# A change to a kernel

A Trainium2 kernel in raw Bass for eight cores. Each change is traced through the code before it is run; then its result is given, and at the end why.

## The inputs

From the reference program:

~~~python
D_MODEL = 2048
BATCH = 4
SEQ = 2048
DEPTH = 1
D_MIX = D_MODEL
ATTN_WIDTH = D_MIX // 2
GMLP_WIDTH = D_MIX - ATTN_WIDTH
ATTN_HEAD_DIM = 128
N_ATTN_HEADS = ATTN_WIDTH // ATTN_HEAD_DIM
DIFF_HALF = ATTN_HEAD_DIM // 2
ROPE_DIM = DIFF_HALF // 4
ROPE_THETA = 500000.0
N_GMLP_HEADS = 8
GMLP_HEAD_DIM = GMLP_WIDTH // N_GMLP_HEADS
CHUNK = 128
Q_BLOCK = 128
QK_WIDTH = N_ATTN_HEADS * 2 * DIFF_HALF
IN_WIDTH = 2 * QK_WIDTH + ATTN_WIDTH + 2 * GMLP_WIDTH
D_FF = 5632
CONV_WIDTH = 3
PLE_DIM = 256
EPS = 1e-6
kernel_name = "hybrid_diffattn_gmlp_convffn_encoder"
def setup_inputs(seed: int = 0) -> dict:
    key = jax.random.key(seed)
    ks = jax.random.split(key, 24)
    f32 = jnp.float32
    nrm = lambda k, shape, s: jax.random.normal(k, shape, f32) * s
    gain = lambda k, shape: 1.0 + 0.05 * jax.random.normal(k, shape, f32)
    L = DEPTH
    x = jax.random.normal(ks[0], (BATCH, SEQ, D_MODEL), f32)
    p = jax.random.normal(ks[1], (DEPTH, BATCH, SEQ, PLE_DIM), f32)
    positions = jnp.broadcast_to(jnp.arange(SEQ, dtype=jnp.int32), (BATCH, SEQ))
    return {
        "x": x,
        "p": p,
        "positions": positions,
        "g_mix": gain(ks[2], (L, D_MODEL)),
        "w_in": nrm(ks[3], (L, D_MODEL, IN_WIDTH), D_MODEL ** -0.5),
        "lambda_q1": nrm(ks[4], (L, DIFF_HALF), 0.1),
        "lambda_k1": nrm(ks[5], (L, DIFF_HALF), 0.1),
        "lambda_q2": nrm(ks[6], (L, DIFF_HALF), 0.1),
        "lambda_k2": nrm(ks[7], (L, DIFF_HALF), 0.1),
        "g_subln": gain(ks[8], (L, ATTN_HEAD_DIM)),
        "gmlp_ln_g": gain(ks[9], (L, GMLP_WIDTH)),
        "gmlp_ln_b": nrm(ks[10], (L, GMLP_WIDTH), 0.02),
        "w_spatial": nrm(ks[11], (L, N_GMLP_HEADS, CHUNK, CHUNK), CHUNK ** -0.5),
        "b_spatial": gain(ks[12], (L, N_GMLP_HEADS, CHUNK)),
        "w_out": nrm(ks[13], (L, D_MIX, D_MODEL), D_MIX ** -0.5),
        "g_ffn": gain(ks[14], (L, D_MODEL)),
        "w_up": nrm(ks[15], (L, D_MODEL, 2 * D_FF), D_MODEL ** -0.5),
        "conv_w": nrm(ks[16], (L, CONV_WIDTH, 2 * D_FF), CONV_WIDTH ** -0.5),
        "conv_b": nrm(ks[17], (L, 2 * D_FF), 0.02),
        "w_down": nrm(ks[18], (L, D_FF, D_MODEL), D_FF ** -0.5),
        "g_ple": gain(ks[19], (L, D_MODEL)),
        "w_ple_gate": nrm(ks[20], (L, D_MODEL, D_MODEL), D_MODEL ** -0.5),
        "w_ple_up": nrm(ks[21], (L, PLE_DIM, D_MODEL), PLE_DIM ** -0.5),
        "g_final": gain(ks[22], (D_MODEL,)),
    }
~~~

## The kernel

This version passes the check below. Parts that the changes do not touch are left out, as marked.

~~~python
import itertools
import math
from contextlib import ExitStack
import numpy as np
import concourse.bass as bass
import concourse.mybir as mybir
from concourse.bass_utils import run_bass_kernel_spmd
F32 = mybir.dt.float32
BF16 = mybir.dt.bfloat16
I32 = mybir.dt.int32
AF = mybir.ActivationFunctionType
ALU = mybir.AluOpType
AX = mybir.AxisListType
D = 2048
S = 2048
NOWN = 1024
DFF = 5632
EPS = 1e-6
TWO_PI = 2.0 * math.pi
NB = 342
BLK = ((0, 342), (342, 342), (684, 342))
NT = 1026
GROUPS = ((0, 15), (15, 15), (30, 14))
OJ = list(range(8, 16)) + list(range(8))
class Sig:
    def __init__(self, sem, known):
        self.sem, self.known, self.n, self.value = sem, known, 0, {}
    def mark(self, key=None, by=1):
        self.n += by
        if key is not None:
            assert key not in self.value, key
            self.value[key] = self.n
        return self.sem, by
    def at(self, key):
        return self.sem, 1 if self.known is None else self.known[key]
def build_nc():
    known = build(None)[1]
    return build(known)[0]
def build(known):
    nc = bass.Bass("TRN2", target_bir_lowering=False, dynamic_dma_scratch_size=4096)
    def din(name, shape, dt=F32):
        return nc.dram_tensor(name, list(shape), dt, kind="ExternalInput").ap()
# ... lines 43 to 65 left out
    y_d = nc.dram_tensor("y", [16, 128, NOWN], F32, kind="ExternalOutput").ap()
    TOTAL = 225000 // 4
    with ExitStack() as es:
        big = es.enter_context(nc.sbuf_tensor("big", [128, TOTAL], F32))
        ps = es.enter_context(nc.psum_tensor("ps", [128, 8, 512], F32))
        sigs = {}
        def sig(name):
            s = Sig(es.enter_context(nc.semaphore(name)), None if known is None else known["sig"][name])
            sigs[name] = s
            return s
        top = [0]
        def carve(nbytes):
            o = top[0]
            top[0] += (nbytes + 31) // 32 * 32
            assert top[0] <= TOTAL * 4, top[0]
            return o
# ... lines 82 to 105 left out
        ZW = carve(6 * 4096)
        ZT = carve(2 * 4128)
        ZR = carve(4128)
        ZRO = carve(4128)
        ZS = carve(3 * 2080)
# ... lines 111 to 122 left out
        ZQ = carve(1376)
# ... lines 124 to 132 left out
        XS = [V(Z4 + i * 4096, F32, 1024) for i in range(4)]
        SQ = [V(Z6 + i * 4096, F32, 1024) for i in range(2)]
        ACC = [V(Z6 + 8192 + i * 4096, F32, 1024) for i in range(2)]
        TC = V(ZT, F32, 1032)
        TS = V(ZT + 4128, F32, 1032)
        rown = V(ZR, F32, 1032)
        roth = V(ZRO, F32, 1024)
        KS = [V(ZS + i * 2080, BF16, 1040) for i in range(3)]
        KB = [V(ZS + i * 1040, BF16, 512) for i in range(6)]
        RT = [V(Z6 + 8256 + i * 2048, F32, 512) for i in range(4)]
        TO = [V(Z4 + i * 4096, F32, 1024) for i in range(2)]
# ... lines 144 to 152 left out
        SPT = [ut[0][:, 0:512], ut[1][:, 0:512]]
# ... lines 154 to 156 left out
        RQ = [V(ZRO + 640, F32, 342), V(ZRO + 2016, F32, 342)]
        ZH = [Z1 + 4104 * j + 2736 for j in range(8)]
        Pb = [V(o, BF16, 2, NB) for o in [ZT + i * 1368 for i in range(6)] + [ZS + 4104] + ZH[0:5]]
        NP = len(Pb)
        XO = V(ZS, F32, 2, NB)
        OO = V(ZS + 2736, F32, NB)
        qz = [V(o, BF16, 2, NB) for o in (ZRO + 2052, carve(1376))]
        RM = V(ZR + 2 * 1368, F32, NB)
        LA = V(ZR, F32, 2, NB)
        S3 = [[V(ZRO + i * 684, BF16, NB) for i in range(3)], [V(o, BF16, NB) for o in (ZH[5], ZH[5] + 684, ZH[6])]]
        RS = V(ZH[7], F32, NB)
        hsq = V(ZQ, F32, NB)
        h = V(Z1, F32, 16, NT)
        ZE = Z1 + 65664
# ... lines 171 to 179 left out
        hac3 = ta[0]
# ... lines 181 to 185 left out
        sqc = [V(ZT + i * 4128, F32, 512) for i in range(2)]
        def b3(ap):
            return ap[:, 0:3 * NB].rearrange("p (a b) -> p a b", a=3)
        def h2(j):
            return h[:, j, 0:1024].rearrange("p (a b) -> p a b", a=2)
        WK, WV, WKR, WQ, WO, WFF = 0, 6, 14, 32, 40, 88
# ... lines 192 to 199 left out
        for g, (p0, n) in enumerate(GROUPS):
            stages += [("up", p) for p in range(p0 + (1 if g else 0), p0 + n)]
            if g < 2:
                stages.append(("up", GROUPS[g + 1][0]))
            stages.append(("down", g))
        WUP, WDN = {}, {}
        for kind, p in stages:
# ... lines 207 to 213 left out
        WG = len(wsrc)
        wsrc += [wg_d[t] for t in range(16)]
        NWT = len(wsrc)
        MID = (0, 6, 1, 2, 7, 3, 4, 8, 5, 0, 9, 6, 1, 10, 2, 7, 11, 3, 4, 12, 8, 5, 0, 9, 6)
        def wslot(n):
            if n < 60:
                return n % 6
            if n < 85:
                return MID[n - 60]
            return (n - 84) % 6 if n < WG + 6 else n - WG
        WOFF = [ZW + i * 4096 for i in range(6)] + [Z3 + i * 4096 for i in range(8)] + [Z4 + 20480 + i * 4096 for i in range(2)]
        def wt(n, a=16, b=128):
            return V(WOFF[wslot(n)], BF16, a, b)
        w_in = [sig("weight_slot%d" % i) for i in range(16)]
        w_done = {}
        x_in = [sig("x_slot%d" % i) for i in range(4)]
        c_in = {n: sig("const_" + n) for n in ("gcols", "invf", "lamv", "gsub", "lncols", "cw", "wsT", "bias", "pT", "wpu")}
        pos_in = sig("positions")
        kb_out = [sig("k_piece%d_moved" % i) for i in range(6)]
        ks_out = [sig("q_piece%d_moved" % i) for i in range(3)]
        h_in = [sig("residual%d" % i) for i in range(8)]
        hh_in = [sig("residual_halo%d" % i) for i in range(2)]
        y_out = [sig("y_stored%d" % i) for i in range(4)]
        pe_k = sig("pe_keys_and_norms")
        pe_v = sig("pe_values")
        pe_g = sig("pe_gating_and_queries")
        pe_s = sig("pe_scores")
        pe_o = sig("pe_attention_sums")
        pe_w = sig("pe_output_projection")
        pe_u = sig("pe_up")
        pe_d = sig("pe_down")
        pe_p = sig("pe_gate")
        a_x = sig("act_x")
        a_t = sig("act_tables")
        a_g = sig("act_gating")
        a_e = sig("act_exp")
        a_n = sig("act_attention_norms")
        a_h = sig("act_residual")
        a_f = sig("act_ffn")
        a_p = sig("act_gate")
        d_c = sig("dve_constants")
        d_x = sig("dve_x_and_keys")
        d_t = sig("dve_tables")
        d_g = sig("dve_gating_and_queries")
        d_n = sig("dve_attention")
        d_m = sig("dve_mixing")
        d_h = sig("dve_residual")
        d_f = sig("dve_ffn")
        d_p = sig("dve_gate")
        p_x = sig("pool_x")
        p_f = sig("pool_ffn")
        def used(n, s, key):
            w_done[n] = (s, key)
        XB = ((xgb, 0, roth, 8), (xgb, 1, roth, 12), (xga, 0, rown, 0), (xga, 1, rown, 4))
        x_src = [xo_d[bk, i] for bk in range(2) for i in range(8)] + [xa_d[bk, i] for bk in range(2) for i in range(8)]
        x_src += [xh_d[i] for i in range(2)]
        MORE = {0: (0, 1, 2, 3), 2: (4,), 3: (5,), 4: (6,), 5: (7,)}
        SQN = [(b, i) for b in range(4) for i in range(1, 8)]
        VBANK = (6, 7, 0, 1, 2, 3)
        TB = ((0, 1, 2), (3, 4, 5))
        units = [(b, hh) for b in range(3) for hh in range(8)]
        TABLE = ["pos", "ang"] + [s + str(i) for i in range(2) for s in "ABCDEFGH"]
        side = [("halo", 0), ("halo", 1)] + [(s, 0) for s in TABLE] + [("norm", 0)] + [(s, 1) for s in TABLE]
        def side_steps(n):
            a = sum(1 + (i + 1) % 2 for i in range(n))
            return side[a:] if n == 31 else side[a:a + 1 + (n + 1) % 2]
        def rope_pieces(dst, src, which, c, x0, n):
            d0 = 64 * c + 48 + 8 * which
            return dst[d0:d0 + 8, :, x0:x0 + n], src[64 * c:64 * c + 64, 0:n]
        def rest_pieces(j):
            out = []
            for ch in range(16):
                a0, a1 = max(128 * j, 48 * ch), min(128 * j + 128, 48 * ch + 48)
                if a0 < a1:
                    out.append((64 * (ch % 2) + a0 - 48 * ch, ch // 2, a0 - 128 * j, a1 - a0))
            return out
        def vbank_before(n, b):
            return max((m for m in range(n) if VBANK[m % 6] == b), default=None)
        FILL = (2, 2) + (0,) * 9 + (2, 2, 2, 2, 2, 2, 1, 2, 1, 0, 0, 2, 2, 2, 1, 1, 1, 1, 1, 1, 0)
        NSTEP = 16 * 24
        LAG = 2
# ... lines 295 to 306 left out
        for k in range(NSTEP + LAG):
            ready += [(b, j) for half in range(2) for b, j, n in fills.get((k, half), ()) if n == 15]
            if k < NSTEP and k % 16 in (2, 12) and ready:
                flush[k] = ready.pop(0)
        flush_end = ready + [(b, j) for r in rest for b, j, n in r if n == 15]
        def obank(b, j):
            return 7 if b == 0 or j < 14 else j - 14
        DB = ((6, 7), (0, 1), (2, 3), (4, 5))
# ... lines 315 to 320 left out
        GB = ((0, 384), (384, 384), (768, 256))
        def tensor_program(pe):
            def mm(out, lhsT, rhs, start, stop):
                return pe.matmul(out, lhsT=lhsT, rhs=rhs, start=start, stop=stop)
            def weight(n):
                pe.wait_ge(*w_in[wslot(n)].at(n))
# ... lines 327 to 340 left out
            def norm_sums(key, acc, n, tiles, b):
                mm(ps[:, b, 0:n], onesf, acc[:, 0:n], True, True).then_inc(*pe_k.mark(("row", key)))
                for t in range(tiles):
                    m = mm(ps[:, b + 1, t:t + 1], acc[:, t * 128:(t + 1) * 128], onesf[:, 0:1], True, True)
                m.then_inc(*pe_k.mark(("col", key)))
# ... lines 346 to 357 left out
            def value_bank(n):
                b = VBANK[n % 6]
                m = vbank_before(n, b)
                if m is not None:
                    pe.wait_ge(*a_x.at(("v", m)))
                elif b < 6:
                    pe.wait_ge(*d_x.at(("rest", b + 2, 3)))
                else:
                    pe.wait_ge(*d_x.at(("col", 3)))
                return b
            def value_mm(n, b, kc, half):
                i = n % 16
                xg, t = (xgb, i) if i < 8 else (xga, i - 8)
                return mm(ps[:, b, :], xg[:, kc, t * 128:(t + 1) * 128], wt(WV + 4 * half + kc // 4, 4, 512)[:, kc % 4, :], kc == 0, kc == 15)
            def value_side(n):
                if ("norm", 0) in side_steps(n):
                    pe.wait_ge(*d_x.at(("rest", 7, 3)))
                    pe.wait_ge(*d_x.at("halo_fold"))
                    norm_sums("halo", ACC[1], 2, 1, 4)
# ... lines 377 to 416 left out
            def own_tile(w, t, name):
                weight(w)
                for bi, (x0, n) in enumerate(BLK):
                    for kc in range(16):
                        m = mm(ps[:, TB[t % 2][bi], 0:n], wt(w)[:, kc, :], xga[:, kc, x0:x0 + n], kc == 0, kc == 15)
                m.then_inc(*pe_g.mark((name, t)))
                used(w, pe_g, (name, t))
# ... lines 424 to 464 left out
            def split_sum(weights, i, bank):
                for n in range(3):
                    m = mm(ps[:, bank, 0:NB], weights, S3[i][n], n == 0, n == 2)
                return m
# ... lines 469 to 482 left out
            def weighted(k):
# ... lines 484 to 492 left out
                if kt % 8 == 7:
# ... lines 494 to 497 left out
                    for w in range(16):
                        g = w % 4
                        m = mm(ps[32 * g:32 * g + 32, 6, 0:NB], onesb[:, 0:32], Pb[(k - 7 + w // 2) % NP][:, w % 2, :],
                               kt == 7 and w < 4, kt == 15 and w >= 12)
                    m.then_inc(*pe_o.mark(("sum", k // 8)))
            bank7 = [(a_g, ("v", 17))]
            def spatial(n):
                grp, hh = n // 8, n % 8
                pe.wait_ge(*bank7[0][0].at(bank7[0][1]))
                if n == 0:
                    pe.wait_ge(*d_g.at(("vn", 8)))
                for i in range(4):
                    m = mm(ps[:, 7, i * 128:(i + 1) * 128], gel[:, 4 * grp + i, hh * 128:(hh + 1) * 128], wsTb[:, hh, :], True, True)
                m.then_inc(*pe_o.mark(("sp", n)))
                bank7[0] = (d_m, ("sp", n))
            def spatial_halo():
                pe.wait_ge(*bank7[0][0].at(bank7[0][1]))
                for hh in range(8):
                    m = mm(ps[:, 7, 2 * hh:2 * hh + 2], gel[:, 8, hh * 128:(hh + 1) * 128], wsTb[:, hh, 0:2], True, True)
                m.then_inc(*pe_o.mark("sp_halo"))
                bank7[0] = (d_m, "sp_halo")
            def sub_norm(u):
                pe.wait_ge(*bank7[0][0].at(bank7[0][1]))
                pe.wait_ge(*d_n.at(("sq3", u)))
                split_sum(onesb, 1, 7).then_inc(*pe_o.mark(("sub", u)))
                bank7[0] = (d_n, ("rm", u))
            def row_sum(u, c):
                if c == 0:
                    pe.wait_ge(*d_n.at(("s3", u)))
                else:
                    pe.wait_ge(*a_n.at(("ln", u, 0)))
                split_sum(selw[c], 0, 6).then_inc(*pe_o.mark(("row", u, c)))
# ... lines 530 to 665 left out
            def norm_sum(bk, again, b):
                c0, n = GB[bk]
                mm(ps[:, b, 0:n], onesf, hac3[:, c0:c0 + n], True, True).then_inc(*pe_p.mark(("ss", bk, again)))
            for bk, (c0, n) in enumerate(GB):
                for j in range(16):
# ... lines 671 to 676 left out
                    else:
                        pe.wait_ge(*d_p.at(("a", g - 4)))
                    if g == 3:
                        pe.wait_ge(*d_p.at(("rstd", 0, 0)))
                    for kc in range(16):
                        if g == 0:
                            pe.wait_ge(*a_f.at(("xp", kc)))
                        m = mm(ps[:, ga, 0:n], wt(WG + j)[:, kc, :], xp[:, kc, c0:c0 + n], kc == 0, kc == 15)
                    m.then_inc(*pe_p.mark(("g", g)))
                    if g == 0:
                        pe.wait_ge(*d_f.at("sums"))
                        norm_sum(0, 0, 6)
                        norm_sum(1, 0, 7)
                        norm_sum(2, 0, 5)
                    if g >= 4:
                        pe.wait_ge(*d_p.at(("b", g - 4)))
                    if j == 3 and bk > 0:
                        pe.wait_ge(*d_p.at(("sum", bk - 1, 15)))
                        norm_sum(bk - 1, 1, 7)
                        pe.wait_ge(*d_p.at(("rstd", bk - 1, 1)))
                    if g == 0:
                        pe.wait_ge(*c_in["pT"].at(0))
                        pe.wait_ge(*c_in["wpu"].at(0))
                    elif g == 2:
                        pe.wait_ge(*d_p.at(("rstd", 2, 0)))
                    elif g == 3:
                        pe.wait_ge(*d_p.at(("rstd", 1, 0)))
                    for kc in range(2):
                        m = mm(ps[:, pb, 0:n], wpu[:, kc, j * 128:(j + 1) * 128], pTb[:, kc, c0:c0 + n], kc == 0, kc == 1)
                    m.then_inc(*pe_p.mark(("p", g)))
            c0, n = GB[2]
            pe.wait_ge(*d_p.at(("a", 44)))
            pe.wait_ge(*d_p.at(("sum", 2, 14)))
            mm(ps[:, 0, 0:n], onesf, hac3[:, c0:c0 + n], True, False)
            pe.wait_ge(*a_p.at(("sq", 47)))
            mm(ps[:, 0, 0:n], onesf, sqc[1][:, 0:n], False, True).then_inc(*pe_p.mark("last"))
        def scalar_program(ac):
            def act(out, in_, func, **kw):
                return ac.activation(out=out, in_=in_, func=func, **kw)
            def piece(blk, i):
                p = 8 * blk + i
                xg, bk = XB[blk][0], XB[blk][1]
                xs = XS[p % 4]
                ac.wait_ge(*x_in[p % 4].at(p))
                if p == 0:
# ... lines 722 to 724 left out
                if i == 0:
                    if blk >= 2:
                        ac.wait_ge(*pe_k.at(("col", blk - 2)))
                    act(ACC[blk % 2], xs, AF.Square).then_inc(*a_x.mark(("sq", blk, 0)))
                else:
                    q = SQN.index((blk, i))
                    if q >= 2:
                        ac.wait_ge(*d_x.at(("add",) + SQN[q - 2]))
                    act(SQ[q % 2], xs, AF.Square).then_inc(*a_x.mark(("sq", blk, i)))
            def norm(key, dst, n, tile, tiles):
                ac.wait_ge(*d_x.at(("row", key)))
                act(dst, dst, AF.Ln).then_inc(*a_x.mark(("row_ln", key)))
                ac.wait_ge(*a_x.at(("row_ln", key)))
                act(dst, dst, AF.Exp, scale=-0.5).then_inc(*a_x.mark(("row", key)))
                tok = rtok[:, tile:tile + tiles]
                ac.wait_ge(*d_x.at(("col", key)))
                act(tok, tok, AF.Ln).then_inc(*a_x.mark(("col_ln", key)))
                ac.wait_ge(*a_x.at(("col_ln", key)))
                act(tok, tok, AF.Exp, scale=-0.5).then_inc(*a_x.mark(("col", key)))
# ... lines 744 to 760 left out
            def value_side(n):
                for what, which in side_steps(n):
                    if what == "halo":
                        ac.wait_ge(*x_in[which].at(32 + which))
                        ac.wait_ge(*d_x.at(("add",) + SQN[26 + which]))
                        act(SQ[which], XS[which], AF.Square).then_inc(*a_x.mark(("sq", "halo", which)))
                    elif what == "norm":
                        norm("halo", rown[:, 1024:1026], 2, 16, 1)
                    elif what[0] == "G":
                        tab = ((TO, (TC, TS))[which][int(what[1])])[:, 0:(1024, NT)[which]]
                        ac.wait_ge(*d_t.at((which, "F" + what[1])))
                        act(tab, angk[:, 0:(1024, NT)[which]], AF.Sin).then_inc(*a_t.mark((which, what)))
            for n in range(32):
                i = n % 16
                T = 8 + i if i < 8 else i - 8
# ... lines 776 to 785 left out
            for half in range(2):
# ... lines 787 to 789 left out
                for t in range(9):
                    n = 9 * half + t
                    T = t if t < 8 else 16
# ... lines 793 to 805 left out
            def row_log(u, c):
                ac.wait_ge(*pe_o.at(("row", u, c)))
                if u:
                    ac.wait_ge(*d_n.at(("o", u - 1)))
                else:
                    ac.wait_ge(*d_g.at(("q", 7)))
                act(LA[:, c, :], ps[:, 6, 0:NB], AF.Ln).then_inc(*a_n.mark(("ln", u, c)))
            def row_inverse(u):
                ac.wait_ge(*a_n.at(("ln", u, 1)))
                act(LA, LA, AF.Exp, scale=-1.0).then_inc(*a_n.mark(("inv", u)))
            def sub_log(u):
                ac.wait_ge(*d_n.at(("rm", u)))
                act(RM, RM, AF.Ln).then_inc(*a_n.mark(("rm_ln", u)))
            def sub_rstd(u):
                ac.wait_ge(*a_n.at(("rm_ln", u)))
                act(RM, RM, AF.Exp, scale=-0.5).then_inc(*a_n.mark(("rm", u)))
            hsq_last = [None]
            def square(b, j):
                hd = h[:, j, b * NB:(b + 1) * NB]
                ac.wait_ge(*d_h.at((b, j)))
                if j == 0:
                    act(hacc[:, b * NB:(b + 1) * NB], hd, AF.Square).then_inc(*a_h.mark(("sq", b, j)))
                else:
                    if hsq_last[0]:
                        ac.wait_ge(*d_h.at(("sq",) + hsq_last[0]))
                    act(hsq, hd, AF.Square).then_inc(*a_h.mark(("sq", b, j)))
                    hsq_last[0] = (b, j)
            for k in range(NSTEP):
# ... lines 834 to 836 left out
                if k >= NP:
                    ac.wait_ge(*pe_o.at(("sum", (k - NP) // 8)))
                elif k == 6:
                    ac.wait_ge(*ks_out[1].at(("q", 7)))
# ... lines 841 to 861 left out
            def mlp_rows(j):
                ac.wait_ge(*d_h.at((1, j)))
                act(hg[:, j, 0:2 * NB], h[:, j, 0:2 * NB], AF.Copy, scale=gcols[:, 1, j:j + 1]).then_inc(*a_h.mark(("hg0", j)))
# ... lines 865 to 885 left out
            for kind, p in stages:
# ... lines 887 to 907 left out
                elif p == 2:
                    for j in range(16):
# ... lines 910 to 912 left out
                        if j == 0:
                            ac.wait_ge(*a_f.at(("silu", 43)))
                            act(hac3, hd, AF.Square).then_inc(*a_f.mark(("ss", 0)))
                        else:
                            if j >= 3:
                                ac.wait_ge(*d_f.at(("ssum", j - 2)))
                            act(sq2[j % 2], hd, AF.Square).then_inc(*a_f.mark(("ss", j)))
            def final_rstd(bk, again):
                c0, n = GB[bk]
                r = rffn[:, c0:c0 + n]
                ac.wait_ge(*d_p.at(("rstd", bk, again)))
                act(r, r, AF.Ln).then_inc(*a_p.mark(("rstd_ln", bk, again)))
                ac.wait_ge(*a_p.at(("rstd_ln", bk, again)))
                act(r, r, AF.Exp, scale=-0.5).then_inc(*a_p.mark(("rstd", bk, again)))
            def finish(g):
                bk, j = g // 16, g % 16
                c0, n = GB[bk]
                hd = h[:, j, c0:c0 + n]
                if g == 47:
                    ac.wait_ge(*d_p.at("dummy"))
                    act(dummy, dummy, AF.Ln).then_inc(*a_p.mark("dummy"))
                ac.wait_ge(*d_p.at(("h", g)))
                if j == 0:
                    ac.wait_ge(*pe_p.at(("ss", bk, 0)))
                    act(hac3[:, c0:c0 + n], hd, AF.Square).then_inc(*a_p.mark(("sq", g)))
                else:
                    if j >= 3:
                        ac.wait_ge(*d_p.at(("sum", bk, j - 2)))
                    elif bk:
                        ac.wait_ge(*d_p.at(("sum", bk - 1, 13 + j)))
                    act(sqc[j % 2][:, 0:n], hd, AF.Square).then_inc(*a_p.mark(("sq", g)))
                ac.wait_ge(*a_p.at(("sq", g)))
                act(hd, hd, AF.Copy, scale=gcols[:, 3, j:j + 1]).then_inc(*a_p.mark(("scaled", g)))
            for g in range(48):
                bk, j = g // 16, g % 16
                n = GB[bk][1]
                if g == 0:
                    for b in range(3):
                        final_rstd(b, 0)
                if j == 3 and bk > 0:
                    final_rstd(bk - 1, 1)
                t = gt[g % 4][:, 0:n]
                ac.wait_ge(*d_p.at(("a", g)))
                act(t, t, AF.Sigmoid).then_inc(*a_p.mark(("sig", g)))
                if g:
                    finish(g - 1)
            finish(47)
            final_rstd(2, 1)
        def vector_program(ve):
            def tt(out, a, b, op):
                return ve.tensor_tensor(out=out, in0=a, in1=b, op=op)
            def stt(out, a, s, b, op0, op1):
                return ve.scalar_tensor_tensor(out=out, in0=a, scalar=s, in1=b, op0=op0, op1=op1)
            def ts(out, a, s, op):
                return ve.tensor_scalar(out=out, in0=a, scalar1=s, scalar2=None, op0=op)
            def ts2(out, a, s1, s2, op0, op1):
                return ve.tensor_scalar(out=out, in0=a, scalar1=s1, scalar2=s2, op0=op0, op1=op1)
            def copy(out, a):
                return ve.tensor_copy(out=out, in_=a)
            ve.memset(onesf, 1.0).then_inc(*d_c.mark())
            ve.memset(onesb, 1.0).then_inc(*d_c.mark())
            ve.memset(selw[0], 0.0).then_inc(*d_c.mark())
            ve.memset(selw[1], 0.0).then_inc(*d_c.mark("zero"))
            ve.memset(dummy, 1.0).then_inc(*d_p.mark("dummy"))
            ve.wait_ge(*d_c.at("zero"))
            for g in range(4):
                ve.memset(selw[g % 2][32 * g:32 * g + 32, :], 1.0 / 32).then_inc(*d_c.mark("selw" if g == 3 else None))
            def piece(blk, i):
                a = ACC[blk % 2]
                if i == 0:
                    return
                ve.wait_ge(*a_x.at(("sq", blk, i)))
                if i > 1:
                    ve.wait_ge(*d_x.at(("add", blk, i - 1)))
                tt(a, a, SQ[SQN.index((blk, i)) % 2], ALU.add).then_inc(*d_x.mark(("add", blk, i)))
                if i == 7:
                    ve.wait_ge(*d_x.at(("add", blk, 7)))
                    tt(a[:, 0:512], a[:, 0:512], a[:, 512:1024], ALU.add).then_inc(*d_x.mark(("fold", blk)))
            def norm(key, dst, n, tile, tiles, b):
                ve.wait_ge(*pe_k.at(("row", key)))
                ts2(dst, ps[:, b, 0:n], 1.0 / D, EPS, ALU.mult, ALU.add).then_inc(*d_x.mark(("row", key)))
                ve.wait_ge(*pe_k.at(("col", key)))
                ts2(rtok[:, tile:tile + tiles], ps[:, b + 1, 0:tiles], 1.0 / D, EPS, ALU.mult, ALU.add).then_inc(*d_x.mark(("col", key)))
            kb_last = {}
            kb_n = [0]
            def k_slot():
                i = kb_n[0] % 6
                if kb_n[0] >= 6:
                    ve.wait_ge(*kb_out[i].at(kb_n[0] - 6))
                kb_n[0] += 1
                return i
# ... lines 1004 to 1034 left out
            def halo(i):
                a = ACC[1]
                ve.wait_ge(*x_in[i].at(32 + i))
                tt(xga[:, 8 * i:8 * i + 8, 1024:1152], XS[i].rearrange("p (a b) -> p a b", a=8),
                   gcols[:, 0, 8 * i:8 * i + 8].unsqueeze(2).broadcast_to([128, 8, 128]), ALU.mult).then_inc(*d_x.mark(("halo_x", i)))
                ve.wait_ge(*a_x.at(("sq", "halo", i)))
                if i == 0:
                    ve.wait_ge(*pe_k.at(("col", 3)))
# ... lines 1043 to 1165 left out
            def query_pad(u):
                b, hh = units[u]
                if u >= 2:
                    ve.wait_ge(*pe_s.at(16 * (u - 1) - 1))
                if b == 0:
                    for t in (0, 1, 2 + 3 * hh // 4, min(7, 2 + (96 * hh + 95) // 128)):
                        ve.wait_ge(*ks_out[(0, 1, 2, 0, 1, 2, 0, 1)[t]].at(("q", t)))
                if u < 2:
                    ve.wait_ge(*d_g.at(("zero", u)))
                for c in range(2):
                    copy(qz[u % 2][64 * c:64 * c + 64, c, :], qT[64 * c:64 * c + 64, hh, b * NB:(b + 1) * NB]).then_inc(
                        *d_n.mark(("qz", u) if c else None))
# ... lines 1178 to 1194 left out
            def split3(src, i, key):
                copy(S3[i][0], src).then_inc(*d_n.mark((key, 0)))
                ve.wait_ge(*d_n.at((key, 0)))
                tt(RS, src, S3[i][0], ALU.subtract).then_inc(*d_n.mark((key, 1)))
                ve.wait_ge(*d_n.at((key, 1)))
                copy(S3[i][1], RS).then_inc(*d_n.mark((key, 2)))
                ve.wait_ge(*d_n.at((key, 2)))
                tt(S3[i][2], RS, S3[i][1], ALU.subtract).then_inc(*d_n.mark(key))
# ... lines 1203 to 1215 left out
            def spatial_halo():
                hx = ut[0][:, 0:16].rearrange("p (a b) -> p a b", a=8)
                ve.wait_ge(*pe_o.at("sp_halo"))
                ve.wait_ge(*d_m.at(("mix", 14)))
                tt(hx, ps[:, 7, 0:16].rearrange("p (a b) -> p a b", a=8), lncols[:, 0, :].unsqueeze(2).broadcast_to([128, 8, 2]), ALU.mult).then_inc(
                    *d_m.mark("halo_scale"))
                ve.wait_ge(*d_m.at("halo_scale"))
                tt(hx, hx, biash[:, :, 0:2], ALU.add).then_inc(*d_m.mark("halo_bias"))
                ve.wait_ge(*d_m.at("halo_bias"))
                tt(mixG[:, :, 1024:1026], mixG[:, :, 1024:1026], hx, ALU.mult).then_inc(*d_m.mark("sp_halo"))
            def sub_norm(u):
                ve.wait_ge(*pe_o.at(("sub", u)))
                ts2(RM, ps[:, 7, 0:NB], 1.0 / 128, EPS, ALU.mult, ALU.add).then_inc(*d_n.mark(("rm", u)))
            def take_sums(u):
                ve.wait_ge(*pe_o.at(("o", 16 * u + 15)))
                if u:
                    ve.wait_ge(*d_n.at(("sq3", u - 1)))
                copy(XO, ps[:, 4:6, 0:NB]).then_inc(*d_n.mark(("xo", u)))
                ve.wait_ge(*pe_o.at(("sum", 2 * u + 1)))
                if u:
                    ve.wait_ge(*pe_o.at(("row", u - 1, 1)))
                split3(ps[:, 6, 0:NB], 0, ("s3", u))
            def project(b, j):
                hd = h[:, j, b * NB:(b + 1) * NB]
                ve.wait_ge(*pe_w.at((b, j)))
                if b == 0 and j % 2 == 0:
                    ve.wait_ge(*h_in[j // 2].at("first"))
                tt(hd, hd, ps[:, obank(b, j), 0:NB], ALU.add).then_inc(*d_h.mark((b, j)))
            def add_square(b, j):
                ha = hacc[:, b * NB:(b + 1) * NB]
                if j:
                    ve.wait_ge(*a_h.at(("sq", b, j)))
                    if j > 1:
                        ve.wait_ge(*d_h.at(("sq", b, j - 1)))
                    tt(ha, ha, hsq, ALU.add).then_inc(*d_h.mark(("sq", b, j)))
            def combine(u):
                ve.wait_ge(*a_n.at(("inv", u)))
                tt(OO, XO[:, 0, :], LA[:, 0, :], ALU.mult).then_inc(*d_n.mark())
                stt(LA[:, 1, :], XO[:, 1, :], neglam, LA[:, 1, :], ALU.mult, ALU.mult).then_inc(*d_n.mark(("o2", u)))
                ve.wait_ge(*d_n.at(("o2", u)))
                tt(OO, OO, LA[:, 1, :], ALU.add).then_inc(*d_n.mark(("o", u)))
                ve.wait_ge(*d_n.at(("o", u)))
                tt(RM, OO, OO, ALU.mult).then_inc(*d_n.mark(("oo", u)))
            def split_square(u):
                ve.wait_ge(*d_n.at(("oo", u)))
                if u:
                    ve.wait_ge(*pe_o.at(("sub", u - 1)))
                split3(RM, 1, ("sq3", u))
            def mixer_rows(u):
                b, hh = units[u]
                ve.wait_ge(*a_n.at(("rm", u)))
                stt(mixA[:, hh, b * NB:(b + 1) * NB], OO, gsubc, RM, ALU.mult, ALU.mult).then_inc(*d_n.mark(("out", u)))
                ve.wait_ge(*d_n.at(("out", u)))
# ... lines 1269 to 1314 left out
            def late_add(m_):
                ve.wait_ge(*a_h.at(("late", m_)))
                if m_ > 1:
                    ve.wait_ge(*d_h.at(("late", m_ - 1)))
                tt(hacc2, hacc2, hq[OJ[m_] % 2], ALU.add).then_inc(*d_h.mark(("late", m_) if m_ < 15 else "sums"))
# ... lines 1320 to 1332 left out
            for kind, p in stages:
# ... lines 1334 to 1361 left out
                else:
                    for j in range(16):
                        b = DB[dn % 4][0]
                        ve.wait_ge(*pe_d.at(dn))
                        tt(h2(j), h2(j), ps[:, b:b + 2, :], ALU.add).then_inc(*d_f.mark(("down", dn)))
                        if p == 2 and j:
                            ve.wait_ge(*a_f.at(("ss", j)))
                            if j > 1:
                                ve.wait_ge(*d_f.at(("ssum", j - 1)))
                            tt(hac3, hac3, sq2[j % 2], ALU.add).then_inc(*d_f.mark(("ssum", j) if j < 15 else "sums"))
                        dn += 1
            def final_scale(bk, again, b):
                c0, n = GB[bk]
                ts2(rffn[:, c0:c0 + n], ps[:, b, 0:n], 1.0 / D, EPS, ALU.mult, ALU.add).then_inc(*d_p.mark(("rstd", bk, again)))
            def add_square_p(g):
                bk, j = g // 16, g % 16
                c0, n = GB[bk]
                if j:
                    ac_ = hac3[:, c0:c0 + n]
                    ve.wait_ge(*a_p.at(("sq", g)))
                    if j > 1:
                        ve.wait_ge(*d_p.at(("sum", bk, j - 1)))
                    tt(ac_, ac_, sqc[j % 2][:, 0:n], ALU.add).then_inc(*d_p.mark(("sum", bk, j)))
            fin = []
            lastc = []
            def store_ready(g):
                bk, j = g // 16, g % 16
                c0, n = GB[bk]
                hd = h[:, j, c0:c0 + n]
                ve.wait_ge(*a_p.at(("rstd", bk, 1)))
                ve.wait_ge(*a_p.at(("scaled", g)))
                tt(hd, hd, rffn[:, c0:c0 + n], ALU.mult).then_inc(*d_p.mark(("y", g)))
            def finish(g):
                bk, j = g // 16, g % 16
                c0, n = GB[bk]
                hd = h[:, j, c0:c0 + n]
                t = gt[g % 4][:, 0:n]
                if g == 47:
                    add_square_p(lastc.pop(0))
                ve.wait_ge(*pe_p.at(("p", g)))
                ve.wait_ge(*a_p.at(("sig", g)))
                tt(t, ps[:, 2 * (g % 4) + 1, 0:n], t, ALU.mult).then_inc(*d_p.mark(("b", g)))
                ve.wait_ge(*d_p.at(("b", g)))
                tt(hd, hd, t, ALU.add).then_inc(*d_p.mark(("h", g)))
                if lastc:
                    add_square_p(lastc.pop(0))
                if g < 47:
                    lastc.append(g)
                fin.append(g)
                if fin[0] // 16 < bk and (j >= 3 or fin[0] // 16 < bk - 1) and g < 47:
                    store_ready(fin.pop(0))
            for g in range(48):
                bk, j = g // 16, g % 16
                c0, n = GB[bk]
                if g == 0:
                    for i in range(3):
                        ve.wait_ge(*pe_p.at(("ss", i, 0)))
                        final_scale(i, 0, (6, 7, 5)[i])
                if j == 3 and bk > 0:
                    ve.wait_ge(*pe_p.at(("ss", bk - 1, 1)))
                    final_scale(bk - 1, 1, 7)
                ve.wait_ge(*pe_p.at(("g", g)))
                if j == 0:
                    ve.wait_ge(*a_p.at(("rstd", bk, 0)))
                if g >= 4:
                    ve.wait_ge(*d_p.at(("h", g - 4)))
                tt(gt[g % 4][:, 0:n], ps[:, 2 * (g % 4), 0:n], rffn[:, c0:c0 + n], ALU.mult).then_inc(*d_p.mark(("a", g)))
                if g:
                    finish(g - 1)
            finish(47)
            while len(fin) > 16:
                store_ready(fin.pop(0))
            ve.wait_ge(*pe_p.at("last"))
            final_scale(2, 1, 0)
            while fin:
                store_ready(fin.pop(0))
        def gpsimd_program(pl):
            def weight(n):
                src, s = wsrc[n], wslot(n)
                before = max((m for m in range(n) if wslot(m) == s), default=None)
                if s >= 6 and 60 <= n < 85 and before is None:
                    pl.wait_ge(*pe_s.at(16 * (11 + s) - 1))
                elif n >= WG + 6:
                    pl.wait_ge(*pe_d.at(47))
                elif before is not None and known is not None:
                    name, value = known["done"][before]
                    pl.wait_ge(sigs[name].sem, value)
                dst = V(WOFF[s], BF16, 2048) if len(src.shape) == 2 else V(WOFF[s], BF16, src.shape[1], 128)
                pl.dma_start(out=dst, in_=src).then_inc(*w_in[s].mark(n, 16))
            def piece(blk, i):
                p = 8 * blk + i
                xg, bk = XB[blk][0], XB[blk][1]
                pl.wait_ge(*x_in[p % 4].at(p))
                if p == 0:
                    pl.wait_ge(*c_in["gcols"].at(0))
                k1 = 2 * i + 1
                pl.tensor_scalar(out=xg[:, k1, bk * 512:bk * 512 + 512], in0=XS[p % 4][:, 512:1024], scalar1=gcols[:, 0, k1:k1 + 1], scalar2=None,
                                 op0=ALU.mult).then_inc(*p_x.mark(p))
            weight(0)
            weight(1)
            for i in range(8):
                piece(0, i)
                if i in (2, 4, 6, 7):
                    pl.wait_ge(*a_x.at(("copy", 0, (1, 3, 5, 7)[(2, 4, 6, 7).index(i)])))
                    weight((2, 3, 4, 5)[(2, 4, 6, 7).index(i)])
            for blk in range(1, 4):
                for i in range(8):
                    piece(blk, i)
            for n in range(6, 12):
                weight(n)
            pl.dma_start(out=wsTb, in_=wsT_d).then_inc(*c_in["wsT"].mark(0, 16))
            for n in range(12, 94):
                weight(n)
            pl.wait_ge(*pe_o.at(("sum", 47)))
            for i in range(2):
                pl.memset(hf[i][:, 0:1], 0.0).then_inc(*p_f.mark("zero" if i else None))
            for n in range(94, WUP[34] + 8):
                weight(n)
            pl.wait_ge(*pe_d.at(31))
            pl.dma_start(out=pTb, in_=pT_d).then_inc(*c_in["pT"].mark(0, 16))
            pl.dma_start(out=wpu, in_=wpu_d).then_inc(*c_in["wpu"].mark(0, 16))
            for n in range(WUP[34] + 8, NWT):
                weight(n)
        def sync_program(sp):
            def const(name, out, in_):
                sp.dma_start(out=out, in_=in_).then_inc(*c_in[name].mark(0, 16))
            def x_piece(p):
                if p >= 4:
                    sp.wait_ge(*a_x.at(("sq", (p - 4) // 8, (p - 4) % 8)))
                    sp.wait_ge(*p_x.at(p - 4))
                if p < 34:
                    sp.dma_start(out=XS[p % 4], in_=x_src[p]).then_inc(*x_in[p % 4].mark(p, 16))
            kb_n = [0]
            def move_keys(pieces, blk, key):
                i = kb_n[0] % 6
                col = (1024 if blk < 2 else 0) + XB[blk][1] * 512
                sp.wait_ge(*d_x.at(key))
                for n, (d0, hh, s0, m) in enumerate(pieces):
                    sp.dma_start(out=kT[d0:d0 + m, hh, col:col + 512], in_=KB[i][s0:s0 + m, :]).then_inc(
                        *kb_out[i].mark(kb_n[0] if n == len(pieces) - 1 else None, 16))
                kb_n[0] += 1
            def move_rotated(blk, which):
                i = kb_n[0] % 6
                col = (1024 if blk < 2 else 0) + XB[blk][1] * 512
                sp.wait_ge(*d_x.at(("rope", blk, which)))
                for c in range(2):
                    dst, src = rope_pieces(kT, KB[i], which, c, col, 512)
                    sp.dma_start(out=dst, in_=src).then_inc(*kb_out[i].mark(kb_n[0] if c else None, 16))
                kb_n[0] += 1
                if kb_n[0] > 26:
                    kb_out[i].mark("all", 0)
# ... lines 1513 to 1520 left out
            for blk in range(4):
# ... lines 1522 to 1528 left out
                for t in range(2, 8):
                    move_keys(rest_pieces(t - 2), blk, ("rest", t, blk))
                    if blk < 3 and t < 6 and 8 * blk + 14 + t < 34:
                        x_piece(8 * blk + 14 + t)
            sp.wait_ge(*a_x.at(("sq", 3, 7)))
            sp.wait_ge(*p_x.at(31))
            sp.dma_start(out=posi[:, 0:1024], in_=pos_d[0]).then_inc(*pos_in.mark(0, 16))
# ... lines 1536 to 1542 left out
            def move_queries(s, pieces, t):
                for n, (d0, hh, s0, m) in enumerate(pieces):
                    sp.dma_start(out=qT[d0:d0 + m, hh, 0:NT], in_=KS[s][s0:s0 + m, 0:NT]).then_inc(
                        *ks_out[s].mark(("q", t) if n == len(pieces) - 1 else None, 16))
# ... lines 1547 to 1554 left out
            def residual_first(i):
                sp.dma_start(out=h[:, 2 * i:2 * i + 2, 0:512], in_=src_h[0][i]).then_inc(*h_in[i].mark(None, 16))
                sp.dma_start(out=h[:, 2 * i:2 * i + 2, 512:684], in_=src_h[1][i][:, :, 0:172]).then_inc(*h_in[i].mark("first", 16))
            def residual_last(i):
                sp.wait_ge(*h_in[i].at("first"))
                sp.dma_start(out=h[:, 2 * i:2 * i + 2, 684:1024], in_=src_h[1][i][:, :, 172:512]).then_inc(*h_in[i].mark("last", 16))
            def residual_halo(i):
                src = xh_d[i].rearrange("p (a b) -> p a b", a=8)[:, :, 0:2]
                sp.dma_start(out=h[:, 8 * i:8 * i + 8, 1024:1026], in_=src).then_inc(*hh_in[i].mark("tail", 16))
# ... lines 1564 to 1571 left out
                        sp.wait_ge(*d_m.at("sp_halo"))
                    residual_first(u - 5)
                else:
                    residual_last(u - 9)
            residual_halo(1)
            sp.wait_ge(*pe_o.at(("sum", 47)))
            residual_last(0)
            residual_last(1)
            sp.wait_ge(*pe_o.at(("sub", 23)))
            residual_last(2)
            residual_last(3)
            residual_halo(0)
            for g in range(48):
                bk, j = g // 16, g % 16
                c0, n = GB[bk]
                sp.wait_ge(*d_p.at(("y", g)))
                sp.dma_start(out=y_d[j, :, c0:c0 + n], in_=h[:, j, c0:c0 + n]).then_inc(*y_out[j % 4].mark(g, 16))
            for i in range(4):
                sp.wait_ge(*y_out[i].at(44 + i))
        with nc.Block() as block:
            @block.tensor
            def _(eng):
                tensor_program(eng)
            @block.scalar
            def _(eng):
                scalar_program(eng)
            @block.vector
            def _(eng):
                vector_program(eng)
            @block.gpsimd
            def _(eng):
                gpsimd_program(eng)
            @block.sync
            def _(eng):
                sync_program(eng)
        done = {n: (next(m for m in sigs if sigs[m] is s), s.value[key]) for n, (s, key) in w_done.items()}
    return nc, {"sig": {n: s.value for n, s in sigs.items()}, "done": done}
def make_in_maps(inp):
    x = np.asarray(inp["x"], np.float32)
    p = np.asarray(inp["p"], np.float32)[0]
    pos = np.asarray(inp["positions"], np.int32)
    sq = lambda k: np.ascontiguousarray(np.asarray(inp[k], np.float32)[0])
    ca = np.ascontiguousarray
    w_in, w_out, w_up, w_down = sq("w_in"), sq("w_out"), sq("w_up"), sq("w_down")
    w_gate, w_pleup = sq("w_ple_gate"), sq("w_ple_up")
    rep = lambda v: ca(np.broadcast_to(v, (128,) + v.shape))
    cols = lambda v: ca(v.reshape(-1, 128).T)
    gcols = ca(np.stack([cols(sq("g_mix")), cols(sq("g_ffn")), cols(sq("g_ple")), cols(np.asarray(inp["g_final"], np.float32))], axis=1))
    lncols = ca(np.stack([cols(sq("gmlp_ln_g")), cols(sq("gmlp_ln_b"))], axis=1))
    gsub = ca(sq("g_subln").reshape(128, 1))
    lamv = rep(np.stack([sq("lambda_q1"), sq("lambda_k1"), sq("lambda_q2"), sq("lambda_k2")]))
    invf = np.tile(np.repeat((500000.0 ** (-np.arange(0, 16, 2, dtype=np.float32) / 16)).astype(np.float32), 8), 2).reshape(128, 1)
    def ftiles(w):
        n = w.shape[1] // 128
        return ca(w.reshape(16, 128, n, 128).transpose(2, 1, 0, 3).reshape(n, 128, 2048))
    def ttiles(w):
        return ca(w.reshape(4, 4, 128, 2, 512).transpose(3, 0, 2, 1, 4).reshape(2, 4, 128, 2048))
# ... lines 1629 to 1635 left out
    wpu = ca(w_pleup.reshape(2, 128, D).transpose(1, 0, 2))
    ws = sq("w_spatial")
    bs = sq("b_spatial")
    cwv = sq("conv_w")
    cbv = sq("conv_b")
    def xpieces(t, n):
        k = 1024 // n
        f = t.T.reshape(16 // k, k, 128, t.shape[0] // n, n)
        return ca(f.transpose(3, 0, 2, 1, 4).reshape(t.shape[0] // n, 16 // k, 128, 1024))
# ... lines 1645 to 1662 left out
def assemble(results):
    out = np.empty((4, S, D), np.float32)
    for c in range(8):
        b, hf = c // 2, c % 2
        y = np.asarray(results[c]["y"], np.float32).reshape(D, NOWN).T
        if hf == 0:
            out[b, :NOWN] = y
        else:
            out[b, NOWN:] = y[::-1]
    return out
def kernel(**inputs):
    nc = build_nc()
    maps = make_in_maps(inputs)
    res = run_bass_kernel_spmd(nc, maps, core_ids=list(range(8)))
    return assemble(res.results)
~~~

## The check

Each version is built for the chip and then run in the instruction-level simulator with its race detector on. The run must end, and the outputs must be finite and agree with the reference within bounds. A version can fail by a data race, a semaphore race, a deadlock, NaN or inf, wrong values, a read of memory that it has not written, or a refusal by the build. The simulator fills memory that was never written with NaN and refuses most reads of bytes that still belong to an earlier tile.

## Change 1, to the kernel above

~~~diff
--- before.py
+++ after.py
@@ -234,6 +234,7 @@
         h_in = [sig("residual%d" % i) for i in range(8)]
         hh_in = [sig("residual_halo%d" % i) for i in range(2)]
         y_out = [sig("y_stored%d" % i) for i in range(4)]
+        y_tail = [sig("y_last_stored%d" % i) for i in range(2)]
         pe_k = sig("pe_keys_and_norms")
         pe_v = sig("pe_values")
         pe_g = sig("pe_gating_and_queries")
@@ -262,6 +263,7 @@
         d_p = sig("dve_gate")
         p_x = sig("pool_x")
         p_f = sig("pool_ffn")
+        p_g = sig("pool_gate")
         def used(n, s, key):
             w_done[n] = (s, key)
         XB = ((xgb, 0, roth, 8), (xgb, 1, roth, 12), (xga, 0, rown, 0), (xga, 1, rown, 4))
@@ -691,7 +693,7 @@
                     if g >= 4:
                         pe.wait_ge(*d_p.at(("b", g - 4)))
                     if j == 3 and bk > 0:
-                        pe.wait_ge(*d_p.at(("sum", bk - 1, 15)))
+                        pe.wait_ge(*p_g.at(("sum", bk - 1, 15)))
                         norm_sum(bk - 1, 1, 7)
                         pe.wait_ge(*d_p.at(("rstd", bk - 1, 1)))
                     if g == 0:
@@ -706,7 +708,7 @@
                     m.then_inc(*pe_p.mark(("p", g)))
             c0, n = GB[2]
             pe.wait_ge(*d_p.at(("a", 44)))
-            pe.wait_ge(*d_p.at(("sum", 2, 14)))
+            pe.wait_ge(*p_g.at(("sum", 2, 14)))
             mm(ps[:, 0, 0:n], onesf, hac3[:, c0:c0 + n], True, False)
             pe.wait_ge(*a_p.at(("sq", 47)))
             mm(ps[:, 0, 0:n], onesf, sqc[1][:, 0:n], False, True).then_inc(*pe_p.mark("last"))
@@ -937,9 +939,9 @@
                     act(hac3[:, c0:c0 + n], hd, AF.Square).then_inc(*a_p.mark(("sq", g)))
                 else:
                     if j >= 3:
-                        ac.wait_ge(*d_p.at(("sum", bk, j - 2)))
+                        ac.wait_ge(*p_g.at(("sum", bk, j - 2)))
                     elif bk:
-                        ac.wait_ge(*d_p.at(("sum", bk - 1, 13 + j)))
+                        ac.wait_ge(*p_g.at(("sum", bk - 1, 16 - j)))
                     act(sqc[j % 2][:, 0:n], hd, AF.Square).then_inc(*a_p.mark(("sq", g)))
                 ac.wait_ge(*a_p.at(("sq", g)))
                 act(hd, hd, AF.Copy, scale=gcols[:, 3, j:j + 1]).then_inc(*a_p.mark(("scaled", g)))
@@ -958,6 +960,11 @@
                     finish(g - 1)
             finish(47)
             final_rstd(2, 1)
+            c0, n = GB[2]
+            for g in range(33, 48, 2):
+                j = g % 16
+                ac.wait_ge(*d_p.at(("y", g)))
+                ac.dma_start(out=y_d[j, :, c0:c0 + n], in_=h[:, j, c0:c0 + n]).then_inc(*y_tail[j % 4 // 2].mark(g, 16))
         def vector_program(ve):
             def tt(out, a, b, op):
                 return ve.tensor_tensor(out=out, in0=a, in1=b, op=op)
@@ -1373,17 +1380,7 @@
             def final_scale(bk, again, b):
                 c0, n = GB[bk]
                 ts2(rffn[:, c0:c0 + n], ps[:, b, 0:n], 1.0 / D, EPS, ALU.mult, ALU.add).then_inc(*d_p.mark(("rstd", bk, again)))
-            def add_square_p(g):
-                bk, j = g // 16, g % 16
-                c0, n = GB[bk]
-                if j:
-                    ac_ = hac3[:, c0:c0 + n]
-                    ve.wait_ge(*a_p.at(("sq", g)))
-                    if j > 1:
-                        ve.wait_ge(*d_p.at(("sum", bk, j - 1)))
-                    tt(ac_, ac_, sqc[j % 2][:, 0:n], ALU.add).then_inc(*d_p.mark(("sum", bk, j)))
             fin = []
-            lastc = []
             def store_ready(g):
                 bk, j = g // 16, g % 16
                 c0, n = GB[bk]
@@ -1396,17 +1393,11 @@
                 c0, n = GB[bk]
                 hd = h[:, j, c0:c0 + n]
                 t = gt[g % 4][:, 0:n]
-                if g == 47:
-                    add_square_p(lastc.pop(0))
                 ve.wait_ge(*pe_p.at(("p", g)))
                 ve.wait_ge(*a_p.at(("sig", g)))
                 tt(t, ps[:, 2 * (g % 4) + 1, 0:n], t, ALU.mult).then_inc(*d_p.mark(("b", g)))
                 ve.wait_ge(*d_p.at(("b", g)))
                 tt(hd, hd, t, ALU.add).then_inc(*d_p.mark(("h", g)))
-                if lastc:
-                    add_square_p(lastc.pop(0))
-                if g < 47:
-                    lastc.append(g)
                 fin.append(g)
                 if fin[0] // 16 < bk and (j >= 3 or fin[0] // 16 < bk - 1) and g < 47:
                     store_ready(fin.pop(0))
@@ -1482,6 +1473,15 @@
             pl.dma_start(out=wpu, in_=wpu_d).then_inc(*c_in["wpu"].mark(0, 16))
             for n in range(WUP[34] + 8, NWT):
                 weight(n)
+            for g in range(47):
+                bk, j = g // 16, g % 16
+                c0, n = GB[bk]
+                if j:
+                    total = hac3[:, c0:c0 + n]
+                    pl.wait_ge(*a_p.at(("sq", g)))
+                    if j > 1:
+                        pl.wait_ge(*p_g.at(("sum", bk, j - 1)))
+                    pl.tensor_tensor(out=total, in0=total, in1=sqc[j % 2][:, 0:n], op=ALU.add).then_inc(*p_g.mark(("sum", bk, j)))
         def sync_program(sp):
             def const(name, out, in_):
                 sp.dma_start(out=out, in_=in_).then_inc(*c_in[name].mark(0, 16))
@@ -1581,13 +1581,15 @@
             residual_last(2)
             residual_last(3)
             residual_halo(0)
-            for g in range(48):
+            for g in list(range(32)) + list(range(32, 48, 2)):
                 bk, j = g // 16, g % 16
                 c0, n = GB[bk]
                 sp.wait_ge(*d_p.at(("y", g)))
                 sp.dma_start(out=y_d[j, :, c0:c0 + n], in_=h[:, j, c0:c0 + n]).then_inc(*y_out[j % 4].mark(g, 16))
             for i in range(4):
-                sp.wait_ge(*y_out[i].at(44 + i))
+                sp.wait_ge(*y_out[i].at(44 + i if i % 2 == 0 else 28 + i))
+            for i in range(2):
+                sp.wait_ge(*y_tail[i].at(45 + 2 * i))
         with nc.Block() as block:
             @block.tensor
             def _(eng):
~~~

### Trace

**Step 1. The hunks in order.**
- Signals: adds `y_tail` (two semaphores) and `p_g` (one).
- `tensor_program`: two waits on the running sums of squares move from `d_p` to `p_g`, before the bank 7 and bank 0 sums.
- `scalar_program` `finish`: the `sqc` reuse waits move to `p_g`, and `13 + j` becomes `16 - j`.
- Scalar tail: new DMAs of `h` to `y_d` for g = 33, 35, ..., 47 on `y_tail`.
- `vector_program`: `add_square_p`, `lastc` and their three call lines go.
- `gpsimd_program`: a new loop over g = 0..46 adds `sqc[j % 2]` into `hac3` and marks `p_g`.
- `sync_program`: stores 0..31 and the even ones from 32; new final waits.

**Step 2. New names and counts.**
`p_g` is marked for bk 0 and 1 with j = 1..15, and for bk 2 with j = 1..14, because `range(47)` stops at g = 46. That makes 44 marks.
- PE reads `("sum", bk - 1, 15)` for bk 1 and 2, giving (0,15) and (1,15), which are values 15 and 30. It also reads (2,14), value 44.
- ScalarE reads `("sum", bk, j - 2)` up to (2,13), and `16 - j` gives 15 and 14.

Every key exists. No printed line still reads a `("sum", ...)` key of `d_p`. Only Pool increments `p_g`, each addition after j = 1 waits for the one before, and j = 1 of a new block waits on a ScalarE square. That square itself waited for (bk-1,15). The count is therefore ordered.

**Step 3. Is the Pool operand legal?**
`pl.tensor_tensor(out=total, in0=total, in1=sqc[j % 2][:, 0:n], op=ALU.add)` reads and writes F32. `sqc` is `V(ZT + i * 4128, F32, 512)` in SBUF, and n is 384 or 256. `hac3` is `ta[0]`, whose definition is left out, but it is a matmul `rhs`, and TensorE's moving operand is read from SBUF. No PSUM operand appears, so the Trainium skill's ban on GpSimd touching PSUM (page "PSUM — Partial Sum Buffer") is not broken. Output and first input have identical access patterns.

**Step 4. Do the squares reach Pool before it reads them?**
- First trip: g = 0 does nothing. For g = 1, Pool waits for `a_p` `("sq", 1)`. ScalarE already wrote `hac3[:, 0:384]` at g = 0 and waited for its own `("sq", 0)`, so both inputs are complete.
- Middle: g = 16 does nothing; g = 17 waits for `("sq", 17)`. ScalarE's g = 16 write covers columns 384..767, after waiting for `("ss", 1, 0)` on PE.
- Last: g = 46 waits for `("sq", 46)` and (2,13), reads `sqc[0]` and marks (2,14).

Consecutive Pool instructions do not order the Q7 cores between themselves, but the running sum carries an explicit `p_g` wait. The read-after-write closes.

**Step 5. Can ScalarE overwrite `sqc` too early?**
Within a block, j = 3 writes `sqc[1]`, whose reader was j = 1; `j - 2` is 1. At g = 17, j = 1 writes `sqc[1]`, last read by sum (0,15), and `16 - 1` is 15. At g = 18, j = 2 writes `sqc[0]`, last read by (0,14), and the index is 14. The old `13 + j` named 14 for j = 1; there the `d_p` count behind `("h", 17)` covered sum 15, because the vector queue did it in `finish(16)`. With the sums on Pool that cover is gone, and the new index supplies it directly. For bk 0, j = 1 and 2 are first uses, and the waits before them are unchanged.

At g = 47, `sqc[1]` waits for (2,13), and no Pool addition reads that square; PE does. Closed.

**Step 6. PE and its banks, now without the `d_p` sum waits.**
Could the higher `d_p` count have protected a bank? At g = 19 the banks are 6 and 7. Bank 7 was last read by VectorE in b(15), and `pe.wait_ge(*d_p.at(("b", g - 4)))` stands just before. The norm sum then writes bank 7, VectorE reads it in `final_scale(bk - 1, 1, 7)`, and PE waits for `("rstd", bk - 1, 1)` before the next write. At g = 35 the same lines give b(31).

At the end, bank 0 was last read by a(44), still waited for. `hac3` columns 768..1023 are complete at (2,14), and `sqc[1]` at `("sq", 47)`. No bank conflict arises.

**Step 7. What else did VectorE's removed waits order?**
`add_square_p` waited for `a_p` `("sq", g)`.
- `store_ready` writes `h`, and it waits for `("scaled", g)` and `("rstd", bk, 1)` itself.
- `a(g)` rewrites `gt[g % 4]` after `("h", g - 4)`.
- `b(g)` waits for `("sig", g)`.
- `final_scale(2, 1, 0)` rewrites `rffn` after `("last")`, which follows `("sq", 47)`, which follows `("h", 47)` on the same `d_p` count as a(47).

None used the removed waits.

**Step 8. Is there a cycle?**
Pool reaches its loop after the last weight, which waits only for `pe_d` 47 or earlier slot users, all before or at the start of the gate stage.
At g = 19, ScalarE's `final_rstd(0, 1)` waits for VectorE, which waits for PE's `("ss", 0, 1)`, which waits for Pool (0,15). Pool waits for `("sq", 15)`, issued by ScalarE in iteration 16. ScalarE's `finish(17)`, in iteration 18, waits for (0,15), which needs nothing later.
At the end, ScalarE waits for (2,13), writes square 47, PE marks `last`, VectorE scales, and ScalarE finishes `rstd` before its DMA waits. VectorE needs nothing from ScalarE after that. No cycle exists.

**Step 9. Stores and semaphore counts.**
VectorE pops `fin` in order: y0 in `finish(19)`, y15 in `finish(34)`, y27 in `finish(46)`. Then y28..y31 follow, and after `last` y32..y47. SP takes 0..31, then 32, 34, ..., 46; ScalarE takes 33..47 odd. All 48 are covered once, and each waits for its `("y", g)`.

`y_tail[j % 4 // 2]`: j = 1, 5, 9, 13 use index 0; j = 3, 7, 11, 15 use index 1. The last keys are 45 and 47, matching `45 + 2 * i`, each 64. For `y_out`, i = 0 and 2 end at 44 and 46; i = 1 and 3 end at 29 and 31, which is `28 + i`. Several DMAs share a semaphore, which the Trainium skill warns about for partial counts (page "DMA: Bandwidth & Descriptors"); here the only waits ask for the full total, so no partial count can satisfy them. Each semaphore is fed by one queue. SP and ACT are both HWDGE issuers.

**Step 10. Left-out lines and weighing.**
The definition of `ta` and parts of the earlier stages are left out; the changed code meets them only through unchanged waits. The riskiest new access is ScalarE's overwrite of `sqc[1]` at g = 17 while Pool may still read it, closed by `ac.wait_ge(*p_g.at(("sum", bk - 1, 16 - j)))`. No fault was found, and the order and operands of the additions are the same as before, so values should hold. The forecast is a pass.

Verdict before the run: it passes the check (chance of passing: 92 in 100).

### Result

The version passed the check. It also gave the right result on a Trainium2 chip.

## Why change 1 passed

A near version failed with a data race:

~~~text
RaceCondition: Single-core race (core 0)
WRITE(big) without proper synchronization with prior op READ(big) which is Pool instruction #296, but this WRITE is only synchronized with Pool instructions through #295.
Prior Instruction I-20481 :  PL TensorTensor out=[dt.float32@big_set+50320:[[56250, 128], [1, 384]]] in=[dt.float32@big_set+50320:[[56250, 128], [1, 384]], dt.float32@big_set+49288:[[56250, 128], [1, 384]]] op=AluOpType.add  update:S[pool_gate]++1
Current Instruction I-16335 : ACT Activation out=[dt.float32@big_set+49288:[[56250, 128], [1, 384]]] in=[dt.float32@big_set+1410:[[56250, 128], [1, 384]], 0, 1, 0] func=ActivationFunctionType.Square  update:S[act_gate]++1
~~~

From that version to this one:

~~~diff
--- before.py
+++ after.py
@@ -942,5 +942,5 @@
                         ac.wait_ge(*p_g.at(("sum", bk, j - 2)))
                     elif bk:
-                        ac.wait_ge(*p_g.at(("sum", bk - 1, 13 + j)))
+                        ac.wait_ge(*p_g.at(("sum", bk - 1, 16 - j)))
                     act(sqc[j % 2][:, 0:n], hd, AF.Square).then_inc(*a_p.mark(("sq", g)))
                 ac.wait_ge(*a_p.at(("sq", g)))
~~~

The weakest place is ScalarE's reuse of `sqc[1]` at g = 17. Pool's last addition of block 0, `("sum", 0, 15)`, reads `sqc[1]`. ScalarE's square for j = 1 overwrites it. `ac.wait_ge(*p_g.at(("sum", bk - 1, 16 - j)))` waits for index 15 there, and for 14 at j = 2, the last reader of `sqc[0]`.

The near version waits with `13 + j`, so for 14. Its message fits: the write is synchronized through Pool instruction #295, while #296 is the reader. The write goes to +49288, and its input +1410 equals 1026 + 384: `h` row j = 1 at column 384, if `Z1` is 0. The width settles the block: the write has 384 columns, and block 2 has only 256. Only at j = 1 does `13 + j` name an earlier sum than `16 - j`, so the write is at g = 17. The Pool output at +50320, 1032 elements above, is then likely `hac3` column 0, block 0.

In the kernel before the change `13 + j` also named 14 at j = 1, but ScalarE's preceding wait on `("h", 17)` of `d_p` covered sum 15, which VectorE had marked earlier in `finish(16)`. Moving the sums to `p_g` removed that cover.

The rule comes from the code and the message: a buffer whose last reader is on another engine may be rewritten only after a wait that covers that reader. The message speaks for the simulator; the near version on a chip is not run.

The trace in hindsight. The forecast was right. Step 5 decided it: it recounted the old index 14, named the `("h", 17)` cover that protected it, and saw that the new index 15 replaces that cover. The near version's message confirms exactly this pair. Recounted: 44 marks on `p_g` (15 + 15 + 14), values 15, 30 and 44, four `y_tail` stores per semaphore for 64, y0 in `finish(19)`, y15 in `finish(34)`, y27 in `finish(46)`. Step 3 inferred that `hac3` lies in SBUF from its use, since `ta` is left out; the message's `big` operands settle that. The pass settles the doubts about a cycle and the stores in the simulator, and the chip run gave the right result.

To carry over. When a running sum moves from one engine to another, recheck each wait for buffer reuse: a wait on another event of the old engine's semaphore may have covered the last reader, so, where no other wait still covers that reader, the index on the new semaphore must name that reader or a later one.
